# A change to a kernel

A Trainium2 kernel in Tile. Each change is traced through the code before it is run; then its result is given, and at the end why.

## The inputs

From the reference program:

~~~python
D_MODEL = 1024
BATCH = 1
SEQ = 512
DEPTH = 1
LN_EPS = 1e-5
RMS_EPS = 1e-6
GLA_HEADS = 4
GLA_DK = D_MODEL // 2
GLA_DV = D_MODEL
GLA_HK = GLA_DK // GLA_HEADS
GLA_HV = GLA_DV // GLA_HEADS
GLA_GATE_RANK = 16
GLA_TAU = 16.0
GLA_CHUNK = 64
MLA_HEADS = 8
MLA_Q_RANK = 384
MLA_KV_RANK = 256
MLA_NOPE = 128
MLA_ROPE = 64
MLA_V = 128
MLA_QK = MLA_NOPE + MLA_ROPE
ROPE_THETA = 10000.0
Q_BLOCK = 128
D_FF = 4 * D_MODEL
N_BRANCH = 2
DEEPNORM_ALPHA = (2.0 * DEPTH) ** 0.25
DEEPNORM_BETA = (8.0 * DEPTH) ** -0.25
IN_SPLITS = (GLA_DK, GLA_DK, GLA_DV, GLA_DV, GLA_GATE_RANK, MLA_Q_RANK, MLA_KV_RANK + MLA_ROPE, N_BRANCH * D_MODEL)
D_IN = sum(IN_SPLITS)
kernel_name = 'hybrid_gla_mla_deepnorm_block'
~~~

The reference program's inputs, by name, type and shape:

~~~text
x: float32 [1, 512, 1024]
positions: int32 [1, 512]
ln_in_g: float32 [1024]
ln_in_b: float32 [1024]
w_in: float32 [1, 1024, 5840]
w_gla_a2: float32 [1, 16, 512]
b_gla_a2: float32 [1, 512]
gla_norm_g: float32 [1, 1024]
w_o_gla: float32 [1, 1024, 1024]
q_a_norm_g: float32 [1, 384]
w_q_b: float32 [1, 384, 1536]
kv_a_norm_g: float32 [1, 256]
w_kv_b: float32 [1, 256, 2048]
w_o_mla: float32 [1, 1024, 1024]
b_gate: float32 [1, 2048]
w_out: float32 [1, 1024, 1024]
ln1_g: float32 [1, 1024]
ln1_b: float32 [1, 1024]
w_ff1: float32 [1, 1024, 4096]
w_ff2: float32 [1, 4096, 1024]
ln2_g: float32 [1, 1024]
ln2_b: float32 [1, 1024]
~~~

## The kernel

This version passes the check below. Parts that the changes do not touch are left out, as marked.

~~~python
import math
from contextlib import ExitStack
import numpy as np
import concourse.bass as bass
import concourse.tile as tile
from concourse import mybir
from concourse._compat import with_exitstack
F32 = mybir.dt.float32
F32R = mybir.dt.float32r
BF = mybir.dt.bfloat16
I32 = mybir.dt.int32
U8 = mybir.dt.uint8
AF = mybir.ActivationFunctionType
ALU = mybir.AluOpType
AX = mybir.AxisListType
P = 128
T = 512
D = 1024
NT = T // P
NK = D // P
LN_EPS = 1e-5
RMS_EPS = 1e-6
GH = 4
HV = 256
MH = 8
QR = 384
KVR = 256
NOPE = 128
ROPE = 64
HQ = NOPE + ROPE
DFF = 4 * D
ALPHA = 2.0 ** 0.25
C_Q, C_K, C_V, C_R, C_A, C_G = 0, 512, 1024, 2048, 3072, 3792
LAT = 720
LQ = 16
LKV = 400
LKR = 656
MAGIC = 12582912.0
# ... lines 39 to 41 left out
PI_F = float(np.nextafter(np.float32(math.pi), np.float32(0.0)))
LEVELS = (1, 2, 4, 8, 16, 32, 64)
PACK_A = P + 2 * NK
PACK_B = 3 + 2 + NK + GH + 2 * NK + 2 * NK + P + 32
@with_exitstack
def tile_hybrid_block(ctx: ExitStack, tc: tile.TileContext, I, out, dbg=None):
    nc = tc.nc
    dbg = dbg or {}
    consts = ctx.enter_context(tc.tile_pool(name="consts", bufs=1))
    pa = ctx.enter_context(tc.tile_pool(name="pa", bufs=32))
    pb = ctx.enter_context(tc.tile_pool(name="pb", bufs=22))
    sm = ctx.enter_context(tc.tile_pool(name="sm", bufs=4))
    pm = ctx.enter_context(tc.tile_pool(name="pm", bufs=4, space=bass.MemoryType.PSUM))
    px = ctx.enter_context(tc.tile_pool(name="px", bufs=4, space=bass.MemoryType.PSUM))
    uid = [0]
    def nm(s):
        uid[0] += 1
        return f"{s}_{uid[0]}"
    TAG_C = ('h0', 'qn', 'PT1', 'res', 'bc', 'T1', 'T2')
    TAG_W = {'wraw': 3, 'whi': 2, 'wlo': 2}
    def A(shape, dt=F32, n="a"):
        tag, bufs = ("C", 8) if n in TAG_C else (n, TAG_W[n]) if n in TAG_W else ("A", 24)
        return pa.tile(shape, dt, tag=tag, bufs=bufs, name=nm(n))
    def B(shape, dt=F32, n="b"):
        return pb.tile(shape, dt, tag="B", name=nm(n))
    def S(shape, dt=F32, n="s"):
        return sm.tile(shape, dt, tag=n, name=nm(n))
    def MM(n="mm"):
        return pm.tile([P, T], F32, tag="mm", name=nm(n))
    def PX(shape=(P, T), dt=F32, n="px"):
        return px.tile(list(shape), dt, tag="px", name=nm(n))
    def f(ap):
        return ap.bitcast(F32)
    act = nc.scalar.activation
    vtt = nc.vector.tensor_tensor
    vts = nc.vector.tensor_scalar
    stt = nc.vector.scalar_tensor_tensor
    gtt = nc.gpsimd.tensor_tensor
    mm = nc.tensor.matmul
    def bcast_row(name):
        t = A([P, D], F32, "bc")
        src = I[name]
        nc.scalar.dma_start(t, bass.AP(tensor=src.tensor, offset=src.offset, ap=[[0, P], [1, D]]))
        return t
    def split(src, hi, lo, scale=None):
        if scale is None:
            act(hi, src, AF.Copy)
            return vtt(lo, src, f(hi), op=ALU.subtract)
        else:
            act(hi, src, AF.Copy, scale=scale)
            return stt(lo, src, scale, f(hi), op0=ALU.mult, op1=ALU.subtract)
    ca = consts.tile([P, PACK_A], F32, name="ca")
    nc.scalar.dma_start(ca, I["c_pack_a"])
    xt = []
    def load_x(*tts):
        for tt in tts:
            t = A([P, D], F32, "x")
            for c in (slice(0, T), slice(T, D)) if tt == 0 else (slice(0, D),):
                nc.sync.dma_start(t[:, c], I["x"][tt * P:(tt + 1) * P, c])
            xt.append(t)
# ... lines 102 to 105 left out
    mhalf = consts.tile([P, 8], F32, name="mhalf")
    nc.vector.memset(mhalf, -0.5)
    identr = consts.tile([P, P], F32R, name="identr")
    identb = consts.tile([P, P], BF, name="identb")
    negb = consts.tile([P, P], BF, name="negb")
    stream = []
    st = {"dma": 0, "spl": 0, "gates": ()}
    DMA_AHEAD, SPLIT_AHEAD = 2, 1
    def plan(name, c0, n, k_lo=0, k_hi=None, heads=None, res=False, per=2):
        w = I[name]
        K = w.shape[0] // P
        k_hi = K if k_hi is None else k_hi
        idx = []
        for k0 in range(k_lo, k_hi, per):
            nk = min(per, k_hi - k0)
            if heads is None:
                src = w.rearrange("(k p) n -> p k n", p=P)
                dmas = [(slice(0, nk), src[:, k0:k0 + nk, c0:c0 + n], None)]
            else:
                hw, h0, nh = heads
                src = w.rearrange("(k p) (h c) -> p k h c", p=P, c=hw)
                cw = n // nh
                dmas = [(kk, src[:, k0 + kk, h0:h0 + nh, c0:c0 + cw], cw) for kk in range(nk)]
            idx.append(len(stream))
            stream.append({"dmas": dmas, "nk": nk, "n": n, "res": res})
        return {"idx": idx, "nk": k_hi - k_lo, "per": per}
    def pump(i):
        while st["dma"] < min(len(stream), i + 1 + DMA_AHEAD):
            e = stream[st["dma"]]
            st["dma"] += 1
            if "src" in e:
                continue
            raw = A([P, e["nk"], T * 2 // e["nk"]], F32, "wraw")
            for sl, src, cw in e["dmas"]:
                dst = raw[:, sl, :e["n"]]
                if cw is not None:
                    dst = dst.rearrange("p (h c) -> p h c", c=cw)
                nc.sync.dma_start(dst, src)
            e["raw"] = raw
        while st["spl"] < min(len(stream), i + 2 + SPLIT_AHEAD):
            e = stream[st["spl"]]
            if st["spl"] > i + e.get("ahead", SPLIT_AHEAD) and not e["res"]:
                break
            nk, n = e["nk"], e["n"]
            hi, lo = [A([P, nk, T * 2 // nk], F32R, w) for w in HOME["a" if e["res"] else e.get("home", "w")]]
            raw = e["src"]() if "src" in e else e.pop("raw")
            with ExitStack() as gates:
                for g in st["gates"]:
                    gates.enter_context(tc.issue_after(g.ins))
                st["ins"] = act(hi[:, :nk, :n], raw[:, :nk, :n], AF.Copy)
                vtt(lo[:, :nk, :n], raw[:, :nk, :n], f(hi[:, :nk, :n]), op=ALU.subtract)
            st["gates"] = ()
            e["w"] = (hi, lo)
            st["spl"] += 1
    def weights(pl, k):
        per = pl["per"]
        i = pl["idx"][k // per]
        pump(i)
        hi, lo = stream[i]["w"]
        return hi[:, k % per, :], lo[:, k % per, :]
    active = []
    def spawn(g):
        active.append(g)
        return g
    def step(g):
        try:
            next(g)
        except StopIteration:
            active.remove(g)
    WID = [2]
    def tick(width):
        for g in list(active[:width or WID[0]]):
            step(g)
    def finish(*gs):
        while any(g in active for g in gs):
            for g in list(active):
                if g in gs:
                    step(g)
    def part(x, i, c):
        return x[i][:, c] if isinstance(x, tuple) else x[:, i, c]
    def gemm_fm(pl, xs, n, evac, width=None, toks=slice(0, T), accs=None, guard=None):
        na = n // P
        accs = accs or [MM() for _ in range(na)]
        for k in range(pl["nk"]):
# ... lines 190 to 192 left out
            for a in range(na):
                c = slice(a * P, (a + 1) * P)
                o = accs[a][:, toks]
                mm(o, hi[:, c], xh, start=first, stop=False)
# ... lines 197 to 202 left out
        if evac is not None:
            for a in range(na):
                evac(a, accs[a])
                if a == na // 2 - 1:
                    pump(pl["idx"][-1] + 1)
        tick(width)
        return accs
    def gemm_tm(pls, xs, n, evac, width=None, tts=range(NT), guard=None, ks=None, accs=None, new=None, fine=False):
        accs = {} if accs is None else accs
        share = n <= 256 and len(pls) == 1 and len(tts) == NT
        nk = pls[0]["nk"]
        for k in ks or range(nk):
            ws = [weights(pl, k) for pl in pls]
            first, last = k == 0, k == nk - 1
            for tt in tts:
                c = slice(tt * P, (tt + 1) * P)
                xh, xl = xs[k][:, 0, c], xs[k][:, 1, c]
                for j, (hi, lo) in enumerate(ws):
                    if first:
                        if share and tt % 2:
                            accs[tt, j] = accs[tt - 1, j][:, 256:]
                        else:
                            accs[tt, j] = (new or MM)()
                    o = accs[tt, j][:, :n]
                    opens = first and not (share and tt % 2)
                    mm(o, xh, hi[:, :n], start=opens, stop=False, skip_group_check=share)
                    mm(o, xh, lo[:, :n], start=False, stop=False, skip_group_check=share)
                    mm(o, xl, hi[:, :n], start=False, stop=last, skip_group_check=share)
                if fine:
                    tick(width)
            if not last and not fine:
                tick(width)
        if evac is None:
# ... lines 236 to 238 left out
        todo = [(tt, j) for tt in tts for j in range(len(pls))]
        for i, (tt, j) in enumerate(todo):
            evac(tt, j, accs[tt, j])
            if i == len(todo) // 2 - 1:
                pump(pls[-1]["idx"][-1] + 1)
        tick(width)
    half = LAT // 2
    PL = {}
    for i in range(2):
        PL["lat", i] = plan("w_in", C_A + i * half, half, res=True)
    PL["q"] = plan("w_in", C_Q, T)
    PL["k"] = plan("w_in", C_K, T)
    for hp in range(2):
        PL["v", hp] = plan("w_in", C_V + hp * T, T)
        PL["r", hp] = plan("w_in", C_R + hp * T, T)
    def plan_qr(g):
        PL["qr", g] = plan("w_q_b", NOPE, 4 * ROPE, heads=(HQ, 4 * g, 4))
    for br in range(2):
        for mb in range(2):
            PL["g", br, mb] = plan("w_in", C_G + br * D + mb * T, T)
        plan_qr(br)
    def plan_pair(pr):
        PL["qn", pr] = plan("w_q_b", 0, 2 * P, heads=(HQ, 2 * pr, 2))
        PL["kn", pr] = plan("w_kv_b", 0, 2 * P, heads=(2 * P, 2 * pr, 2))
        PL["mv", pr] = plan("w_kv_b", P, 2 * P, heads=(2 * P, 2 * pr, 2))
    PL["yg", 0] = plan("w_o_gla", 0, T)
    plan_pair(0)
    PL["yg", 1] = plan("w_o_gla", T, T)
    plan_pair(1)
    plan_pair(2)
    plan_pair(3)
    for mb in range(2):
        PL["ym", mb] = plan("w_o_mla", mb * T, T)
    def plan_zip(key, specs):
        pls = [{"idx": [], "nk": 8, "per": 2} for _ in specs]
        for k0 in range(0, 8, 2):
            for j, (name, c0, kb, res) in enumerate(specs):
                pls[j]["idx"] += plan(name, c0, T, kb + k0, kb + k0 + 2, res=res)["idx"]
        PL[key] = pls
    plan_zip("out", [("w_out", 0, 0, True), ("w_out", T, 0, True)])
    FC = 4
    F1 = [((0, 4), (4, 2), (6, 2))] + [tuple((b, 2) for b in range(0, 8, 2))] * 3
    HOMES = "wwrawarawawawa"
    HOME = {"w": ("whi", "wlo"), "r": ("wraw", "wraw"), "a": ("xh", "xl")}
    WIN = (("11", 0, 0), ("21", 0, 1), ("11", 1, 0), ("21", 1, 1), ("T1", 0, 2), ("T1", 1, 2), ("T2", 0, 3), ("T2", 1, 3),
           ("22", 0, 5), ("22", 1, 5), ("T4", 0, 4), ("T4", 1, 4), ("T3", 0, 6), ("T3", 1, 6))
    fb = 0
    for ci in range(FC):
        nb = 8
        for b, w in F1[ci]:
            PL["f1", ci, b] = plan("w_ff1", (fb + b) * P, w * P, res=(ci == 0 and b == 0), per=8 // w)
        PL["f2", ci] = []
        for n, (op, hf, _) in enumerate(WIN):
            PL["f2", ci].append(len(stream))
            stream.append({"src": lambda q=(ci, op, hf): WQ[q], "nk": 2, "n": T, "res": False,
                           "ahead": 2, "home": "r" if ci == FC - 1 and n == 12 else HOMES[n]})
        fb += nb
    def ln_rows(src, dst, mv, on_act=False):
        bst = S([P, 2, 6], F32, "bst")
        for j in range(2):
            nc.vector.bn_stats(bst[:, j, :], src[:, j * T:(j + 1) * T])
        nc.vector.bn_aggr(mv, bst)
        vts(mv[:, 1:2], mv[:, 1:2], LN_EPS, None, op0=ALU.add)
        gtt(mv[:, 1:2], mv[:, 1:2], mhalf[:, 0:1], op=ALU.pow)
        if on_act:
            nmr = S([P, 1], F32, "nmr")
            stt(nmr, mv[:, 0:1], -1.0, mv[:, 1:2], op0=ALU.mult, op1=ALU.mult)
            act(dst, src, AF.Identity, scale=mv[:, 1:2], bias=nmr)
        else:
            vts(dst, src, mv[:, 0:1], mv[:, 1:2], op0=ALU.subtract, op1=ALU.mult)
    def ln_transpose(rows, g, b, outs, hf, alt=False, n="h0"):
        tk = slice(hf * 256, (hf + 1) * 256)
        for k in range(NK):
            if len(outs) <= k:
                outs.append(A([P, 2, T], F32R, n) if n == "h0" else (B([P, T], F32R, n), B([P, T], F32R, n)))
            p = MM() if alt and k in (4, 5) else PX()
            for i in range(2):
                nc.tensor.transpose(p[:, i * P:(i + 1) * P], rows[2 * hf + i][:, k * P:(k + 1) * P], ident)
            tmp = B([P, 256], F32, "lnt")
            hi, lo = part(outs[k], 0, tk), part(outs[k], 1, tk)
            ha = act(hi, p[:, :256], AF.Identity, scale=g[:, k:k + 1], bias=b[:, k:k + 1])
            if alt and k % 2:
                act(tmp, p[:, :256], AF.Identity, scale=g[:, k:k + 1], bias=b[:, k:k + 1])
            else:
                vts(tmp, p[:, :256], g[:, k:k + 1], b[:, k:k + 1], op0=ALU.mult, op1=ALU.add)
            hd = vtt(lo, tmp, f(hi), op=ALU.subtract)
            if n == "h1":
                st["ln"] = (ha, hd)
            yield hd
    mvin = consts.tile([P, NT, 2], F32, name="mvin")
    hT = []
    def ln_in0():
        for tt in range(2):
            ln_rows(xt[tt], xt[tt], mvin[:, tt, :], on_act=tt == 0)
        yield from ln_transpose(xt, g_in, b_in, hT, 0, alt=True)
    pump(-1)
    last_in = list(ln_in0())[3]
    act(identr, ident, AF.Copy)
    act(identb, ident, AF.Copy)
    cb = consts.tile([P, PACK_B], F32, name="cb")
    nc.scalar.dma_start(cb, I["c_pack_b"])
    cut = np.cumsum([0, 3, 2, NK, GH, 2 * NK, NK, NK, P, 32]).tolist()
    qag, kvg, glg, bga, bgt, ln1g, ln1b, neg, invf = [cb[:, cut[i]:cut[i + 1]] for i in range(9)]
    posi = consts.tile([P, NT], I32, name="posi")
    nc.scalar.dma_start(posi, I["positions"].rearrange("(t p) -> p t", p=P))
    lmask = consts.tile([P, len(LEVELS), 64], U8, name="lmask")
# ... lines 345 to 350 left out
    hbg = consts.tile([P, 2 * NK], F32, name="hbg")
    cs2 = consts.tile([P, NT, ROPE], F32, name="cs2")
    sn2 = consts.tile([P, NT, ROPE], F32, name="sn2")
    def prep():
        with tc.issue_after(last_in.ins):
            vts(hbg, bgt, 0.5, None, op0=ALU.mult)
            nc.vector.tensor_copy(negb, neg)
            nc.vector.tensor_copy(lmask, lmi)
        posf = consts.tile([P, NT], F32, name="posf")
        with tc.issue_after(last_in.ins):
            nc.vector.tensor_copy(posf, posi)
        ang = B([P, NT, 32], F32, "ang")
        for tt in range(NT):
# ... lines 364 to 366 left out
        for sh in (0.0, 0.25):
            kq = B([P, NT, 32], F32, "kq")
            vts(kq, ang, 1.0 / (2.0 * math.pi), sh, op0=ALU.mult, op1=ALU.add)
            vts(kq, kq, MAGIC, None, op0=ALU.add)
            vts(kq, kq, MAGIC, None, op0=ALU.subtract)
            r = B([P, NT, 32], F32, "rr")
            stt(r, kq, -TWO_PI_1, ang, op0=ALU.mult, op1=ALU.add)
            stt(r, kq, -TWO_PI_2, r, op0=ALU.mult, op1=ALU.add)
            stt(r, kq, -TWO_PI_3, r, op0=ALU.mult, op1=ALU.add)
            vts(r, r, sh * 2.0 * math.pi, PI_F, op0=ALU.add, op1=ALU.min)
            vts(r, r, -PI_F, None, op0=ALU.max)
            angs.append(r)
            yield
        act(sn2[:, :, 32:], angs[0], AF.Sin)
        act(cs2[:, :, :32], angs[1], AF.Sin)
        nc.vector.tensor_copy(cs2[:, :, 32:], cs2[:, :, :32])
        vts(sn2[:, :, :32], sn2[:, :, 32:], -1.0, None, op0=ALU.mult)
        yield
    def rope(src, cs, sn, dst, tmp, tmp2):
        vtt(tmp, src, cs, op=ALU.mult)
        vtt(tmp2[..., 0:32], src[..., 32:64], sn[..., 0:32], op=ALU.mult)
        vtt(tmp2[..., 32:64], src[..., 0:32], sn[..., 32:64], op=ALU.mult)
        gtt(dst, tmp, tmp2, op=ALU.add)
    lat = [None] * NT
    def ev_lat(i):
        def e(a, j, ps):
            if lat[a] is None:
                lat[a] = A([P, LAT], F32, "lat")
            if (a + i) % 2 == 0:
                nc.vector.tensor_copy(lat[a][:, i * half:(i + 1) * half], ps[:, :half])
            else:
                act(lat[a][:, i * half:(i + 1) * half], ps[:, :half], AF.Copy)
        return e
    QK = [None] * GH
    def ev_q(a, ps):
        QK[a] = A([P, 2, T], F32, "qk")
        act(QK[a][:, 1, :], ps, AF.Copy, scale=P ** -0.5)
    def ev_k(a, ps):
        nc.vector.tensor_copy(QK[a][:, 0, :], ps)
    qlT, ckT, GL, KKs = [], [], [], []
    aT = B([80, T], F32R, "aT")
    wa = B([80, T], F32R, "wa")
    def rms_T(c0, n, g, outs):
        ss = S([P, NT], F32, "ss")
        for tt in range(NT):
            j = B([P, T], F32, "sqj")
            with tc.issue_after(st["ins"].ins):
                act(j[:, :n], lat[tt][:, c0:c0 + n], AF.Square, accum_out=ss[:, tt:tt + 1])
        vts(ss, ss, 1.0 / n, RMS_EPS, op0=ALU.mult, op1=ALU.add)
        rs = S([P, NT], F32, "rs")
        gtt(rs, ss, mhalf[:, :NT], op=ALU.pow)
        yield
        for tt in range(NT):
            vts(lat[tt][:, c0:c0 + n], lat[tt][:, c0:c0 + n], rs[:, tt:tt + 1], None, op0=ALU.mult)
        yield
        for k in range(n // P):
            p = PX()
            for tt in range(NT):
                nc.tensor.transpose(p[:, tt * P:(tt + 1) * P], lat[tt][:, c0 + k * P:c0 + (k + 1) * P], ident)
# ... lines 426 to 430 left out
    def latents():
        p = PX()
        for tt in range(NT):
            nc.tensor.transpose(p[:16, tt * P:(tt + 1) * P], lat[tt][:, 0:16], ident)
        act(wa, wa2, AF.Copy)
        vtt(wa[64:80], wa2[64:80], f(wa[64:80]), op=ALU.subtract)
        act(aT, wa2, AF.Copy, scale=0.0)
        yield
        for i in (0, 2):
            act(aT[32 * i:32 * i + 16], p[:16, :], AF.Copy)
        at = B([16, T], F32, "at")
        vtt(at, p[:16, :], f(aT[0:16]), op=ALU.subtract)
        nc.vector.tensor_copy(aT[32:48], at)
        yield
        azs = []
        for h in range(GH):
            z = PX()
            mm(z, wa[:, h * P:(h + 1) * P], aT, start=True, stop=True)
            az = B([P, T], F32, "az")
            last = act(az, z, AF.Abs, bias=bga[:, h:h + 1])
            g = B([P, T], F32, "g")
            vts(g, z, bga[:, h:h + 1], 0.0, op0=ALU.add, op1=ALU.min)
            azs.append(az)
            GL.append(g)
# ... lines 455 to 464 left out
        for h in range(GH):
            gtt(GL[h], GL[h], azs[h], op=ALU.subtract)
        yield
    def latents2():
# ... lines 469 to 473 left out
        for tt in range(NT):
# ... lines 475 to 479 left out
        for i in range(2):
            act(krh[:, :, i, :], kr, AF.Copy)
        vtt(krl[:, :, 0, :], kr, f(krh[:, :, 0, :]), op=ALU.subtract)
        yield
        KK = A([P, 2, T], F32R, "KK")
        p = PX(dt=F32R)
        for tt in range(NT):
            nc.tensor.transpose(p[:, tt * P:(tt + 1) * P], krh[:, tt].rearrange("p a b -> p (a b)"), identr)
        act(KK[:, 0, :], f(p), AF.Copy)
        p = PX(dt=F32R)
        for tt in range(NT):
            nc.tensor.transpose(p[:, tt * P:(tt + 1) * P], krl[:, tt].rearrange("p a b -> p (a b)"), identr)
        yield
        act(KK[:, 1, :], f(p), AF.Copy)
        KKs.append(KK)
    def lr(t2, s):
        v = t2[:, 0, :]
        return bass.AP(tensor=v.tensor, offset=v.offset, ap=[v.ap[0], [2 * s, T // (2 * s)], [T + s, 2], [1, s]])
    def pairs(v, s):
        return v.rearrange("p (n two s) -> p n two s", two=2, s=s)
# ... lines 500 to 502 left out
    def proj_v(hp, guard=None):
        hs = (2 * hp, 2 * hp + 1)
        def e(a, j, ps):
            for i, h in enumerate(hs):
                if Vh[h] is None:
                    Vh[h] = (A([P, NT, HV], F32R, "vh"), A([P, NT, HV], F32R, "vl"))
                split(ps[:, i * HV:(i + 1) * HV], Vh[h][0][:, a, :], Vh[h][1][:, a, :])
        gemm_tm([PL["v", hp]], hT, T, e, guard=guard)
    def proj_r(hp):
        hs = (2 * hp, 2 * hp + 1)
        def e(a, j, ps):
            th = B([P, T], F32, "th")
            act(th, ps, AF.Tanh, scale=0.5)
            for i, h in enumerate(hs):
                if Rg[h] is None:
                    Rg[h] = A([P, NT, HV], F32, "rg")
                stt(Rg[h][:, a, :], th[:, i * HV:(i + 1) * HV], 1.0, ps[:, i * HV:(i + 1) * HV],
                    op0=ALU.add, op1=ALU.mult)
        gemm_tm([PL["r", hp]], hT, T, e)
    SS = [None] * GH
    def rows(s):
        return P - s if s >= 32 else P
    def gla_levels(h):
        qk = QK[h]
        QK[h] = None
        rp = A([P, 2, T], F32, "rp")
        nc.vector.tensor_copy(rp[:, 1, :], GL[h])
        nc.gpsimd.memset(rp[:, 0, :], 0.0)
        SD = B([P, NT, P], F32, "SD")
        SDf = SD.rearrange("p t i -> p (t i)")
        s128 = s256 = None
        def advance(s):
            Rv, Pv = pairs(rp[:, 0, :], s), pairs(rp[:, 1, :], s)
            n = T // (2 * s)
            gtt(Rv[:, :, 0, :], Rv[:, :, 0, :], Pv[:, :, 1, s - 1:s].to_broadcast([P, n, s]), op=ALU.add)
            gtt(Pv[:, :, 1, :], Pv[:, :, 1, :], Pv[:, :, 0, s - 1:s].to_broadcast([P, n, s]), op=ALU.add)
        def vec(s):
            E = B([P, T], F32, "E")
            act(pairs(E, s), lr(rp, s), AF.Exp, scale=1.0 / 16.0)
            M = B([P, T], F32, "M")
            vtt(pairs(M, s), pairs(E, s), lr(qk, s), op=ALU.mult)
            if s < 256:
                advance(s)
            return M
        def take(s, p):
            nonlocal s128, s256
            if s <= 64:
                n, m = 64 // s, rows(s)
                mk = lmask[:m, LEVELS.index(s), :].rearrange("p (n s) -> p n s", s=s)
                nc.vector.copy_predicated(
                    SDf[:m].rearrange("p (t n two s) -> p t n two s", t=NT, two=2, s=s)[:, :, :, 1, :],
                    mk[:, None].to_broadcast([m, NT, n, s]),
                    p[:m, :256].rearrange("p (t n s) -> p t n s", t=NT, s=s))
            elif s == 128:
                s128 = B([P, 2, 2, P], F32R, "s128")
                split(p[:, :256].rearrange("p (a b) -> p a b", b=P), s128[:, 0], s128[:, 1])
            else:
                s256 = A([P, 2, 2, 2 * P], F32R, "s256")
                split(p.rearrange("p (a b) -> p a b", b=256), s256[:, 0], s256[:, 1])
# ... lines 562 to 564 left out
        for i in range(2):
            t2 = slice(2 * i * P, 2 * (i + 1) * P)
            act(xs[i][:, :, :P], qk[:, 1, t2].rearrange("p (t i) -> p t i", i=P), AF.Copy)
            vtt(xs[i][:, :, P:], q1[:, 2 * i:2 * i + 2, :],
                qk[:, 1, t2].rearrange("p (t n two) -> p t n two", t=2, two=2)[:, :, :, 1], op=ALU.mult)
        advance(1)
        yield
        px1 = []
        for i in range(2):
            p = PX()
            for t in range(2):
                c = slice((2 * i + t) * P, (2 * i + t + 1) * P)
                mm(p[:, t * 192:(t + 1) * 192], qk[:, 0, c], xs[i][:, t, :], start=True, stop=True)
            px1.append(p)
        s = 2
        M = vec(2)
        yield
        for i, p in enumerate(px1):
            pt = p[:, :384].rearrange("p (t c) -> p t c", c=192)
            d = SD[:, 2 * i:2 * i + 2, :]
# ... lines 585 to 588 left out
        while s < T:
# ... lines 590 to 606 left out
            if s < T:
                M = vec(s)
# ... lines 609 to 615 left out
    def gla_out(h):
# ... lines 617 to 619 left out
        def blk(j, i, w):
            if i == j:
                return sd[:, w, i, :]
            if j // 2 == i // 2:
                return s128[:, w, j // 2, :]
            return s256[:, w, j, (i - 2) * P:(i - 1) * P]
# ... lines 626 to 628 left out
        for i in range(NT):
# ... lines 630 to 638 left out
            if i >= 1:
                yield
        vts(ss, ss, 4.0 / HV, 4.0 * RMS_EPS, op0=ALU.mult, op1=ALU.add)
        rs = S([P, NT], F32, "grs")
        gtt(rs, ss, mhalf[:, :NT], op=ALU.pow)
# ... lines 644 to 649 left out
        for kk in range(2):
            k = 2 * h + kk
            p = PX()
            for tt in range(NT):
                nc.tensor.transpose(p[:, tt * P:(tt + 1) * P], og[tt // 2][:, tt % 2, kk * P:(kk + 1) * P], ident)
# ... lines 655 to 659 left out
    STAG = 3
    QS = [None] * MH
    scale = HQ ** -0.5
    def mla_qr(g):
        qst = []
        def ev_qr(a, j, ps):
            src = ps[:, :4 * ROPE].rearrange("p (h c) -> p h c", c=ROPE)
            csb = cs2[:, a, None, :].to_broadcast([P, 4, ROPE])
            snb = sn2[:, a, None, :].to_broadcast([P, 4, ROPE])
            t1 = B([P, 4, ROPE], F32, "rt1")
            t2 = B([P, 4, ROPE], F32, "rt2")
            rope(src, csb, snb, t1, t1, t2)
            q2 = B([P, 4, 2, ROPE], F32R, "q2")
            split(t1, q2[:, :, 0, :], q2[:, :, 1, :], scale=scale)
            qst.append(q2)
        gemm_tm([PL["qr", g]], qlT, 4 * ROPE, ev_qr)
        def tr():
            for h in range(4):
                p = PX(dt=F32R)
                for tt in range(NT):
                    nc.tensor.transpose(p[:, tt * P:(tt + 1) * P], qst[tt][:, h].rearrange("p a b -> p (a b)"), identr)
                yield
                q = B([P, T], F32R, "QS")
                act(q, f(p), AF.Copy)
                QS[4 * g + h] = q
# ... lines 685 to 689 left out
        def ev_v(a, j, ps):
            t = B([P, 2, 256], F32R, "mv")
            split(ps[:, :256], t[:, 0, :], t[:, 1, :])
            vt[a] = t
        def ev_n(dst, sc):
            def e(a, ps):
                dst[a] = A([P, 2, T], F32R, "qn")
                split(ps, dst[a][:, 0, :], dst[a][:, 1, :], scale=sc)
            return e
# ... lines 699 to 702 left out
    def mla_head(h, hl, qn, kn, vt):
        for _ in range((0 if h == MH - 1 else STAG) * hl):
            yield
        KK, qs = KKs[0], QS[h]
        Ps = []
        P02 = B([P, T], F32, "P02")
        for i in range(NT):
            n = P * (i + 1)
            nn = max(n, 2 * P)
            c = slice(i * P, (i + 1) * P)
            p = PX()
            o = p[:, :nn]
            mm(o, qn[:, 0, c], kn[:, 0, :nn], start=True, stop=False)
# ... lines 716 to 720 left out
            mx = S([P, 1], F32, "mx")
            nc.vector.tensor_reduce(mx, p[:, :n], axis=AX.X, op=ALU.max, negate=True)
            Pm = P02[:, :P] if i == 0 else P02[:, P:] if i == 2 else B([P, T], F32, "Pm")
            sme = S([P, 1], F32, "sme")
            act(Pm[:, :n], p[:, :n], AF.Exp, bias=mx, accum_out=sme)
            nc.vector.reciprocal(sme, sme)
            vts(Pm[:, :n], Pm[:, :n], sme, None, op0=ALU.mult)
            Ps.append(Pm)
            if i != 0:
                yield
        PT = [A([P, 2, T], F32R, "PT0"), A([P, 2, T], F32R, "PT1"), B([P, 2, 256], F32R, "PT2")]
        plan_t = ([(i, 0, i) for i in range(4)], [(i - 1, 1, i) for i in range(1, 4)] + [(3, 3, 3)],
                  [(i - 2, 2, i) for i in range(2, 4)])
        for b, (pl, pt) in enumerate(zip(plan_t, PT)):
            n = len(pl) * P
            p = PX()
            for cc, j, i in pl:
                nc.tensor.transpose(p[:, cc * P:(cc + 1) * P], Ps[i][:, j * P:(j + 1) * P], ident)
# ... lines 739 to 742 left out
        while vt[NT - 1] is None:
            yield
        o = PX()
        for j in range(NT):
            c = slice(hl * P, (hl + 1) * P)
            vh, vl = vt[j][:, 0, c], vt[j][:, 1, c]
            if j == 0:
                ph, pl, od = PT0[:, 0, :], PT0[:, 1, :], o
            elif j == 1:
                ph, pl, od = PT1[:, 0, :384], PT1[:, 1, :384], o[:, 128:]
            elif j == 2:
                ph, pl, od = PT2[:, 0, :], PT2[:, 1, :], o[:, 256:]
            else:
                ph, pl, od = PT1[:, 0, 384:], PT1[:, 1, 384:], o[:, 384:]
            mm(od, vh, ph, start=j == 0, stop=False)
            mm(od, vh, pl, start=False, stop=False)
            mm(od, vl, ph, start=False, stop=j == NT - 1)
        yield
        om = A([P, 2, T], F32R, "omT")
        st["om"] = split(o, om[:, 0, :], om[:, 1, :])
        omT[h] = om
    def ln_in1():
        for i in range(4):
            if i == 0:
                load_x(2)
            if i == 2:
                load_x(3)
            yield
        with tc.issue_after(last_in.ins):
            for tt in (2, 3):
                ln_rows(xt[tt], xt[tt], mvin[:, tt, :])
        yield
        yield from ln_transpose(xt, g_in, b_in, hT, 1, alt=False)
    t_ln1 = spawn(ln_in1())
    t_prep = None
    for hf in range(2):
# ... lines 779 to 789 left out
    def lane_levels():
        for h in range(GH):
            yield from gla_levels(h)
            lv[h] = True
    def lane_out():
        for h in range(GH):
            yield from gla_out(h)
    t_lv, t_out = spawn(lane_levels()), spawn(lane_out())
    def levels_upto(h):
        while not lv[h]:
            step(t_lv)
# ... lines 801 to 810 left out
            def ev_g(a, ps):
                m = mb * 4 + a
                if gt[m] is None:
                    gt[m] = A([P, 2, T], F32, "gt")
                act(gt[m][:, br, :], ps, AF.Tanh, scale=0.5, bias=hbg[:, br * NK + m:br * NK + m + 1])
# ... lines 816 to 818 left out
    def y_gla(mb):
        def ev_y(a, ps):
            g = gt[mb * 4 + a]
            stt(g[:, 0, :], g[:, 0, :], 1.0, ps, op0=ALU.add, op1=ALU.mult)
        gemm_fm(PL["yg", mb], ogT, T, ev_y)
    mT = []
    def y_mla(mb, guard=None):
        def ev_y2(a, ps):
            g = gt[mb * 4 + a]
            stt(g[:, 1, :], g[:, 1, :], 1.0, ps, op0=ALU.add, op1=ALU.mult)
            vtt(g[:, 0, :], g[:, 0, :], g[:, 1, :], op=ALU.add)
            m = A([P, 2, T], F32R, "mT")
            st["om"] = split(g[:, 0, :], m[:, 0, :], m[:, 1, :], scale=0.5)
            mT.append(m)
        gemm_fm(PL["ym", mb], omT_lazy, T, ev_y2, guard=guard)
    class Lazy:
        def __getitem__(self, h):
            while omT[h] is None:
                tick(2)
            return omT[h]
# ... lines 839 to 847 left out
    mv(lambda: finish(*t0))
    t2, mv = mla_pair(2)
    mv(lambda: finish(*t1))
    t3, mv = mla_pair(3)
    mv(lambda: finish(*t2))
    y_mla(0)
    res = []
    def residual():
        for tt in range(NT):
            t = A([P, D], F32, "res")
            nc.sync.dma_start(t, I["x"][tt * P:(tt + 1) * P, :])
            res.append(t)
            yield
        bg, bb = bcast_row("ln_in_g"), bcast_row("ln_in_b")
        yield
        act(bg, bg, AF.Copy, scale=ALPHA)
# ... lines 864 to 867 left out
        for tt in range(NT):
            t = res[tt]
            with tc.issue_after(st["om"].ins):
                stt(t, t, mvin[:, tt, 0:1], bg, op0=ALU.subtract, op1=ALU.mult)
                stt(t, t, mvin[:, tt, 1:2], bb, op0=ALU.mult, op1=ALU.add)
            yield
    def ev_res(a, j, ps):
        vtt(res[a][:, j * T:(j + 1) * T], ps, res[a][:, j * T:(j + 1) * T], op=ALU.add)
    acc01 = {}
    t_res = spawn(residual())
    def out_early():
        gemm_tm(PL["out"], mT, T, None, tts=(0, 1), ks=range(4), accs=acc01, new=PX)
    y_mla(1, out_early)
    h1T = []
    def ln1(hf):
        for tt in (2 * hf, 2 * hf + 1):
            mv = S([P, 2], F32, "mv")
            ln_rows(res[tt], res[tt], mv)
        yield
        for k, _ in enumerate(ln_transpose(res, ln1g, ln1b, h1T, hf, n="h1")):
            if k % 2:
                yield
    gemm_tm(PL["out"], mT, T, ev_res, tts=(0, 1), ks=range(4, NK), accs=acc01)
    finish(t_res)
    t_ln = spawn(ln1(0))
    gemm_tm(PL["out"], mT, T, ev_res, tts=(2, 3), fine=True)
    finish(t_ln)
    st["gates"] = st["ln"]
    t_ln = spawn(ln1(1))
    accs = gemm_fm(PL["f1", 0, 0], h1T, T, None, toks=slice(0, 256))
    finish(t_ln)
    def residual1():
        bg, bb = bcast_row("ln1_g"), bcast_row("ln1_b")
        yield
        with tc.issue_after(st["ln"][1].ins):
            vts(bg, bg, ALPHA, None, op0=ALU.mult)
            vts(bb, bb, ALPHA, None, op0=ALU.mult)
            vtt(res[0], res[0], bg, op=ALU.mult)
        yield
        for tt in range(NT):
            if tt:
                vtt(res[tt], res[tt], bg, op=ALU.mult)
            vtt(res[tt], res[tt], bb, op=ALU.add)
            yield
    def ln2(tt, bst=None):
        mv = S([P, 2], F32, "mv")
        r = res[tt]
        if bst is None:
            bst = S([P, 2, 6], F32, "bst")
            for j in range(2):
                nc.vector.bn_stats(bst[:, j, :], r[:, j * T:(j + 1) * T])
        nc.vector.bn_aggr(mv, bst)
        vts(mv[:, 1:2], mv[:, 1:2], LN_EPS, None, op0=ALU.add)
        gtt(mv[:, 1:2], mv[:, 1:2], mhalf[:, 0:1], op=ALU.pow)
        if tt < 3:
            nmr = S([P, 1], F32, "nmr")
            stt(nmr, mv[:, 0:1], -1.0, mv[:, 1:2], op0=ALU.mult, op1=ALU.mult)
        for j in range(2):
            c = slice(j * T, (j + 1) * T)
            if tt < 3:
                act(r[:, c], r[:, c], AF.Identity, scale=mv[:, 1:2], bias=nmr)
                vtt(r[:, c], r[:, c], gb[0][:, c], op=ALU.mult)
                gtt(r[:, c], r[:, c], gb[1][:, c], op=ALU.add)
            else:
                stt(r[:, c], r[:, c], mv[:, 0:1], gb[0][:, c], op0=ALU.subtract, op1=ALU.mult)
                stt(r[:, c], r[:, c], mv[:, 1:2], gb[1][:, c], op0=ALU.mult, op1=ALU.add)
            nc.sync.dma_start(out[tt * P:(tt + 1) * P, c], r[:, c])
        yield
    def win_load(ci):
        w2 = I["w_ff2"].rearrange("(k p) n -> p k n", p=P)
        for op, i, j in (("12", 0, 1), ("11", 0, 0), ("22", 1, 1), ("21", 1, 0)):
            for hf in range(2):
                t = A([P, 2, T], F32, "wq")
                k0 = 8 * ci + 4 * hf + i
                nc.gpsimd.dma_start(t, w2[:, k0:k0 + 3:2, j * T:(j + 1) * T])
                WQ[ci, op, hf] = t
    def win_sums(ci):
        def held(*a, **kw):
            with ExitStack() as gates:
                if "ev" in st:
                    gates.enter_context(tc.issue_after(st["ev"].ins))
                vtt(*a, **kw)
        for hf in range(2):
            q12 = WQ.pop((ci, "12", hf))
            t1 = WQ[ci, "T1", hf] = A([P, 2, T], F32, "T1")
            held(t1, q12, WQ[ci, "11", hf], op=ALU.subtract)
            yield
            held(q12, WQ[ci, "22", hf], q12, op=ALU.subtract)
            WQ[ci, "T3", hf] = q12
            yield
            t2 = WQ[ci, "T2", hf] = A([P, 2, T], F32, "T2")
            held(t2, q12, WQ[ci, "11", hf], op=ALU.add)
            yield
    def win_hid(R, ops):
        a11, a12, a21, a22 = R[:, 0, :256], R[:, 1, :256], R[:, 0, 256:], R[:, 1, 256:]
        X = A([P, 4, 256], F32, "hx")
        vtt(X[:, 0], a21, a22, op=ALU.add)
        vtt(X[:, 1], X[:, 0], a11, op=ALU.subtract)
        yield
        vtt(X[:, 2], a12, X[:, 1], op=ALU.subtract)
        vtt(X[:, 3], a11, a21, op=ALU.subtract)
        yield
        xh, xl = A([P, 4, 256], F32R, "xh"), A([P, 4, 256], F32R, "xl")
        split(X, xh, xl)
        yield
        t = B([P, 2, 256], F32R, "a22")
        split(a22, t[:, 0], t[:, 1])
        ops[2], ops[3], ops[5], ops[6] = [(xh[:, i], xl[:, i]) for i in range(4)]
        ops[4] = (t[:, 0], t[:, 1])
        yield
    def win_f2(ci, hid):
        bank = {}
        end = ci == FC - 1
        def product(n, pp, t, cols=slice(0, T), new=None):
            op, hf, ph = WIN[n]
            hi, lo = stream[PL["f2", ci][n]]["w"]
            key = ({3: 0, 6: 0, 5: 2}.get(ph, ph), t)
            opens = key not in bank
            if opens:
                bank[key] = (PX if key[0] < 2 else MM)()
            o, c = bank[key], slice(t * P, (t + 1) * P)
            if new is not None:
                o, opens = new, hf == 0 and pp == 0
            while ph not in hid[2 * hf + pp]:
                tick(4)
            xh, xl = hid[2 * hf + pp][ph]
            mm(o, xh[:, c], hi[:, pp, cols], start=opens, stop=False, skip_group_check=True)
            mm(o, xh[:, c], lo[:, pp, cols], start=False, stop=False, skip_group_check=True)
            mm(o, xl[:, c], hi[:, pp, cols], start=False, stop=hf == 1 and pp == 1, skip_group_check=True)
            return o
        for n, (op, hf, ph) in enumerate(WIN[:8] if end else WIN):
            pump(PL["f2", ci][n])
            for pp in range(2):
                for t in range(2):
                    product(n, pp, t)
                tick(4)
            if n in (5, 6):
                t2, q21 = WT.pop((ci, n - 5))
                vtt(t2, t2, q21, op=ALU.subtract)
                WQ[ci, "T4", n - 5] = t2
            if end and n == 6:
                gb.extend([bcast_row("ln2_g"), bcast_row("ln2_b")])
            if hf == 1:
                for t in range(2):
                    o = bank[{3: 0, 6: 0, 5: 2}.get(ph, ph), t]
                    e = B([P, T], F32, "ev")
                    st["ev"] = act(e, o, AF.Copy, scale=-1.0 if ph == 4 else 1.0)
                    for tt, j in (((0, 0),), ((0, 0),), ((2, 1),), ((0, 1),), ((2, 0),), ((0, 1),), ((2, 0), (2, 1)))[ph]:
                        nc.gpsimd.dma_start(res[tt + t][:, j * T:(j + 1) * T], e, accum_op=ALU.add)
            if n == 9 and not end:
                win_load(ci + 1)
        if not end:
            return
        pump(PL["f2", ci][13])
        def tile_product(ns, t, c0=0, w=T, new=None):
            for n in ns:
                for pp in range(2):
                    o = product(n, pp, t, slice(c0, c0 + w), new)
                    tick(4)
            return o
        for t in range(2):
            o = tile_product((8, 9), t)
            vtt(res[t][:, T:], res[t][:, T:], o, op=ALU.add)
            spawn(ln2(t))
        bst = S([P, 4, 6], F32, "bst4")
        for t in range(2):
            r = res[2 + t]
            o = tile_product((12, 13), t)
            for j in (1, 0):
                vtt(r[:, j * T:(j + 1) * T], r[:, j * T:(j + 1) * T], o, op=ALU.add)
            if t == 0:
                o = tile_product((10, 11), t)
                vtt(r[:, :T], r[:, :T], o, op=ALU.subtract)
                spawn(ln2(2))
                continue
            for j in range(2):
                nc.vector.bn_stats(bst[:, 2 + j, :], r[:, T + j * 256:T + (j + 1) * 256])
            for j in range(2):
                c = slice(j * 256, (j + 1) * 256)
                o = tile_product((10, 11), t, j * 256, 256, PX()[:, :256])
                vtt(r[:, c], r[:, c], o, op=ALU.subtract)
                nc.vector.bn_stats(bst[:, j, :], r[:, c])
        finish(spawn(ln2(3, bst)))
    gb = []
    WQ, WT = {}, {}
    for ci in range(FC):
        nb = 8
        hid = []
        if ci == 0:
            win_load(0)
        def ev_h(a, ps):
            r = B([P, T], F32, "relu")
            act(r, ps, AF.Relu)
            if a % 2 == 0:
                hid.append({"R": A([P, 2, T], F32, "hr")})
            ops = hid[-1]
            R = ops["R"]
            act(R[:, a % 2, :], r, AF.Square)
            if a % 2:
                h1 = A([P, 2, 2, 256], F32R, "h1p")
                split(R[:, :, :256], h1[:, 0], h1[:, 1])
                ops[0], ops[1] = [(h1[:, 0, i], h1[:, 1, i]) for i in range(2)]
                spawn(win_hid(R, ops))
        for b, w in F1[ci]:
            if ci == 0 and b == 0:
                gemm_fm(PL["f1", ci, b], h1T, T, ev_h, toks=slice(256, T), accs=accs)
                t_r1 = spawn(residual1())
            else:
                gemm_fm(PL["f1", ci, b], h1T, w * P, ev_h, width=2)
            if b == 0:
                t_ws = spawn(win_sums(ci))
        if ci == 0:
            finish(t_r1)
        finish(t_ws)
        for hf in range(2):
            WT[ci, hf] = (WQ[ci, "T2", hf], WQ[ci, "21", hf])
        win_f2(ci, hid)
_FLAT = {
    'x': (T, D), 'positions': (T,), 'ln_in_g': (D,), 'ln_in_b': (D,), 'w_in': (D, 5840), 'w_gla_a2': (16, 512),
    'w_o_gla': (D, D), 'w_q_b': (QR, MH * HQ), 'w_kv_b': (KVR, MH * 256), 'w_o_mla': (D, D), 'w_out': (D, D),
    'ln1_g': (D,), 'ln1_b': (D,), 'w_ff1': (D, DFF), 'w_ff2': (DFF, D), 'ln2_g': (D,), 'ln2_b': (D,),
}
def _host(inputs):
    arrays = {n: np.ascontiguousarray(np.asarray(inputs[n]).reshape(s)) for n, s in _FLAT.items()}
    def cols(name):
        return np.asarray(inputs[name]).reshape(-1, P).T
    e = np.arange(0, ROPE, 2, dtype=np.float32) / np.float32(ROPE)
# ... lines 1095 to 1097 left out
    lm = np.zeros((P, len(LEVELS), 64), np.int32)
    for li, s in enumerate(LEVELS):
        right = i.reshape(-1, 2, s)[:, 1, :].reshape(-1)
        lm[:, li] = (i[:, None] // (2 * s) == right[None, :] // (2 * s)) & ((i[:, None] // s) % 2 == 0)
# ... lines 1102 to 1108 left out
def kernel(**inputs):
# ... lines 1110 to 1114 left out
    for name, a in _host(inputs).items():
        arrays[f"in_{name}_dram"] = a
        aps[name] = nc.dram_tensor(f"in_{name}_dram", a.shape, mybir.dt.from_np(a.dtype), kind="ExternalInput").ap()
    o = nc.dram_tensor("out_0_dram", (T, D), F32, kind="ExternalOutput").ap()
# ... lines 1119 to 1123 left out
~~~

## The check

Each version is built for the chip and then run in the instruction-level simulator with its race detector on. The run must end, and the outputs must be finite and agree with the reference within bounds. A version can fail by a data race, a semaphore race, a deadlock, NaN or inf, wrong values, a read of memory that it has not written, or a refusal by the build. The simulator fills memory that was never written with NaN and refuses most reads of bytes that still belong to an earlier tile. Tile gives a tile its slot at its first write; tiles of one tag take their slots in the order in which the code first writes them, while other ready work may be reordered; a deadlock over slots is found when the kernel is built.

## Change 1, to the kernel above

~~~diff
--- before.py
+++ after.py
@@ -291,7 +291,7 @@
         for n, (op, hf, _) in enumerate(WIN):
             PL["f2", ci].append(len(stream))
             stream.append({"src": lambda q=(ci, op, hf): WQ[q], "nk": 2, "n": T, "res": False,
-                           "ahead": 2, "home": "r" if ci == FC - 1 and n == 12 else HOMES[n]})
+                           "ahead": 2, "home": (HOMES if ci < FC - 1 else "wwrawarawaaaaa")[n]})
         fb += nb
     def ln_rows(src, dst, mv, on_act=False):
         bst = S([P, 2, 6], F32, "bst")
@@ -919,12 +919,13 @@
         nc.vector.bn_aggr(mv, bst)
         vts(mv[:, 1:2], mv[:, 1:2], LN_EPS, None, op0=ALU.add)
         gtt(mv[:, 1:2], mv[:, 1:2], mhalf[:, 0:1], op=ALU.pow)
-        if tt < 3:
+        on_act = tt == 1
+        if on_act:
             nmr = S([P, 1], F32, "nmr")
             stt(nmr, mv[:, 0:1], -1.0, mv[:, 1:2], op0=ALU.mult, op1=ALU.mult)
         for j in range(2):
             c = slice(j * T, (j + 1) * T)
-            if tt < 3:
+            if on_act:
                 act(r[:, c], r[:, c], AF.Identity, scale=mv[:, 1:2], bias=nmr)
                 vtt(r[:, c], r[:, c], gb[0][:, c], op=ALU.mult)
                 gtt(r[:, c], r[:, c], gb[1][:, c], op=ALU.add)
@@ -995,18 +996,18 @@
             mm(o, xh[:, c], lo[:, pp, cols], start=False, stop=False, skip_group_check=True)
             mm(o, xl[:, c], hi[:, pp, cols], start=False, stop=hf == 1 and pp == 1, skip_group_check=True)
             return o
-        for n, (op, hf, ph) in enumerate(WIN[:8] if end else WIN):
+        def make_t4(hf):
+            t2, q21 = WT.pop((ci, hf))
+            vtt(t2, t2, q21, op=ALU.subtract)
+            WQ[ci, "T4", hf] = t2
+        for n, (op, hf, ph) in enumerate(WIN[:4] if end else WIN):
             pump(PL["f2", ci][n])
             for pp in range(2):
                 for t in range(2):
                     product(n, pp, t)
                 tick(4)
             if n in (5, 6):
-                t2, q21 = WT.pop((ci, n - 5))
-                vtt(t2, t2, q21, op=ALU.subtract)
-                WQ[ci, "T4", n - 5] = t2
-            if end and n == 6:
-                gb.extend([bcast_row("ln2_g"), bcast_row("ln2_b")])
+                make_t4(n - 5)
             if hf == 1:
                 for t in range(2):
                     o = bank[{3: 0, 6: 0, 5: 2}.get(ph, ph), t]
@@ -1018,35 +1019,43 @@
                 win_load(ci + 1)
         if not end:
             return
-        pump(PL["f2", ci][13])
         def tile_product(ns, t, c0=0, w=T, new=None):
             for n in ns:
+                pump(PL["f2", ci][n])
                 for pp in range(2):
                     o = product(n, pp, t, slice(c0, c0 + w), new)
                     tick(4)
             return o
+        def into(tt, j, o, op=ALU.add):
+            r = res[tt][:, j * T:(j + 1) * T]
+            vtt(r, r, o, op=op)
         for t in range(2):
+            o = tile_product((4, 5), t)
+            into(2 + t, 1, o)
+            if t == 0:
+                gb.extend([bcast_row("ln2_g"), bcast_row("ln2_b")])
+            o = tile_product((6, 7), t)
+            into(t, 1, o)
+            if t == 0:
+                make_t4(0)
+                make_t4(1)
             o = tile_product((8, 9), t)
-            vtt(res[t][:, T:], res[t][:, T:], o, op=ALU.add)
+            into(t, 1, o)
             spawn(ln2(t))
-        bst = S([P, 4, 6], F32, "bst4")
-        for t in range(2):
-            r = res[2 + t]
             o = tile_product((12, 13), t)
-            for j in (1, 0):
-                vtt(r[:, j * T:(j + 1) * T], r[:, j * T:(j + 1) * T], o, op=ALU.add)
+            into(2 + t, 1, o)
+            into(2 + t, 0, o)
             if t == 0:
-                o = tile_product((10, 11), t)
-                vtt(r[:, :T], r[:, :T], o, op=ALU.subtract)
+                into(2, 0, tile_product((10, 11), t), ALU.subtract)
                 spawn(ln2(2))
-                continue
-            for j in range(2):
-                nc.vector.bn_stats(bst[:, 2 + j, :], r[:, T + j * 256:T + (j + 1) * 256])
-            for j in range(2):
-                c = slice(j * 256, (j + 1) * 256)
-                o = tile_product((10, 11), t, j * 256, 256, PX()[:, :256])
-                vtt(r[:, c], r[:, c], o, op=ALU.subtract)
-                nc.vector.bn_stats(bst[:, j, :], r[:, c])
+        r, bst = res[3], S([P, 4, 6], F32, "bst4")
+        for j in range(2):
+            nc.vector.bn_stats(bst[:, 2 + j, :], r[:, T + j * 256:T + (j + 1) * 256])
+        for j in range(2):
+            c = slice(j * 256, (j + 1) * 256)
+            o = tile_product((10, 11), 1, j * 256, 256, PX()[:, :256])
+            vtt(r[:, c], r[:, c], o, op=ALU.subtract)
+            nc.vector.bn_stats(bst[:, j, :], r[:, c])
         finish(spawn(ln2(3, bst)))
     gb = []
     WQ, WT = {}, {}
~~~

### Trace

1. The hunks, in order.
 - Chunk `ci == 3` gets homes "wwrawarawaaaaa": entries 10 and 12 move to pool tag A.
 - `ln2` uses the ScalarE path only for `tt == 1`.
 - `make_t4(hf)` replaces the inline T4 code. The end chunk's common loop shrinks to `WIN[:4]`, and `gb.extend` leaves it.
 - `tile_product` pumps each n, and `into` adds PSUM into `res`.
 - The tail runs (4,5), (6,7), (8,9), (12,13), (10,11) for t=0 and then t=1, the last one in halves for t=1. It touches px/pm banks, tags C, A, whi, wlo, wraw, and `WQ`/`WT`.

2. Home string. Both strings hold 14 characters. New homes by n: 0 w, 1 w, 2 r, 3 a, 4 w, 5 a, 6 r, 7 a, 8 w, 9 to 13 a. Every n of `WIN` has an entry.

3. Does each split find its `WQ` source? `pump(i)` splits entries through i+2. The loop ends with pump(3), so through 5. In the tail pump(4) splits 6, pump(5) splits 7, pump(6) splits 8 and pump(7) splits 9. `make_t4(0)` and `make_t4(1)` follow, then pump(8) splits 10 from `WQ[3,"T4",0]` and pump(9) splits 11. The names exist by then. pump(12) splits 12 and 13 from T3, set in `win_sums`. Later pumps find `st["spl"]` at `len(stream)` and do nothing. `make_t4` overwrites T2 in place, and T2's readers, splits 6 and 7, are traced before it. For chunks 0 to 2 it is called at n = 5 and 6 as before: T2,0 was split at pump(4) and T2,1 at pump(5).

4. Weights now live until t=1. Can whi/wlo (2 slots each) hold them? Entries 0 and 1 fill both. Entry 4, split at pump(2), takes entry 0's slot after its products. Entry 8, split at pump(6), takes entry 1's. Nothing further asks for a w home, so 4 and 8 stay. Had 10 kept home w, it would have waited on entry 4, whose t=1 products come later; the new string avoids that.

5. wraw (3 slots). Entry 2 takes two. Entry 6, at pump(4), takes the third plus one of entry 2's, whose products all lie in the `WIN[:4]` loop. Entry 6 then stays, with no later request.

6. Tag A, 24 slots, is the tight one. `h1p` serves ph 0 and 1 only, so its four tiles end with product n=3. After that: xh/xl of four pairs 8, T3 2, "22" 2, "21" 2, making 14. Entries 5 and 7 bring it to 18. Split 8 releases one "22" tile. Entry 9 makes 19 while its source is still held, then that source goes: 18. `make_t4` releases both "21": 16. Entry 10 makes 18, entry 11 makes 20, entry 12 makes 22. Its T3 source goes, then entry 13 makes 23. Even with no T3 released it is 24, so it fits.

7. Can hx/hr tiles still occupy A there? `win_hid` has five resumptions before its last yield, and each of the first four entries brings tick(4) twice. `while ph not in hid[...]` forces the rest by the first ph 2 products. Up to entry 5's split the code is as before. At entry 5 the count is h1p 4 + 14 + entries 3 and 5, which is 22. Any hx or hr still held there ends in generator steps, and neither homes nor order up to there are altered. Growth starts only after these tiles are finished.

8. Tag C, 8 slots: res 4, T1 2, T2 2. `gb.extend` wants two slots for `bc`. Both T1 tiles were last read by splits 4 and 5, at pump(2) and pump(3), before the `bc` writes. T2 lives on as T4: 4 + 2 + 2 = 8. `gb` is filled before the first `spawn(ln2(0))`, so `gb[0]` exists.

9. PSUM accumulation. Keys map 3 and 6 to 0 and 5 to 2. For t=0, bank (0,0) holds P0 from the loop. Entries 6,7 add P3, read into (0,1), and 12,13 add P6, read into (2,0) and (2,1). Bank (2,0) opens at entry 4 with `start` for P2, is read into (2,1), then 8,9 add P5, read into (0,1). The old destination table gives ph2 (2,1), ph3 (0,1), ph5 (0,1), ph6 both, ph4 (2,0) negated. All match the `into` calls, with `ALU.subtract` for ph4. t=1 uses its own banks in the same order. The Trainium skill's "PSUM — Partial Sum Buffer" allows a synchronised read mid-group and says VectorE leaves the written bits alone, so a later start=False product still adds.

10. Are those mid-group reads ordered against the next matmuls? `into` reads the same PSUM tile that the next product writes, so Tile places the wait both ways. VectorE takes one PSUM input and one SBUF input, which that page permits.

11. Banks. px: (0,0), (0,1), (1,0), (1,1) fill 4. The (1,t) tiles end with their `ev` copies at n=3, and (0,0) ends at 12,13 for t=0. The two `PX()` halves therefore find slots. pm: (2,0), (2,1), (4,0) are written; (4,1) is created but never written, and a slot comes only at first write. In the halves `opens` is true only at n=10, pp=0, so n=11 and pp=1 accumulate on it.

12. Is any `res` tile normalised too early? (0,0) and (1,0) get P0 and P1 by accumulate DMAs at n=2 and 3, both t, traced before. (t,1) is complete after 8,9, then `ln2(t)`. res[2] is complete after the ph4 subtract, then `ln2(2)`. res[3]'s upper half is final after 12,13, before `bn_stats` into `bst[:, 2+j]`; the lower quarters follow their subtracts. All four statistics rows are written before `bn_aggr`. The accumulate DMAs and the VectorE adds name the same tiles, so Tile adds completion waits where ranges overlap.

13. `ln2` branches. `nmr` is written and read under the same `on_act`. The `stt` path for tt 0 and 2 computes (r-mean)*g, then *rstd + b, the same value. `ln2(0)`, `ln2(2)` and `ln2(1)` are each stepped by a later `tick(4)`, so no output row is left unwritten. `ln2(3, bst)` is finished explicitly.

14. Left out: parts of `gemm_fm` and `gemm_tm`. The altered tail does not rest on them.

15. Weighing. No fault was found. The riskiest new access is entry 13's pair of A slots, taken while entries 5 to 12 still await t=1. It is closed by the count of 23 of 24, which rests on `h1p` ending in the `WIN[:4]` loop and on `make_t4` freeing "21" before pump(8). The forecast is that the version passes.

Verdict before the run: it passes the check (chance of passing: 90 in 100).

### Result

The version passed the check.

## Why change 1 passed

A near version deadlocked:

~~~text
DeadlockException: Deadlock detected!
Tile whi_1520_7741 (needed by I-7743, InstActivation from kernel.py::155) is waiting for a slot of tag 'whi' of pool 'pa' (bufs=2); all of that tag's slots are held by whi_1501_7648, whi_1516_7718.
If the tiles on a line above must be live at the same time, raise bufs= for their tag or give some of them another tag.
  line 1128, in kernel: with _tile.TileContext(nc, schedule_with_timeline_sim=True) as tc:
~~~

From that version to this one:

~~~diff
--- before.py
+++ after.py
@@ -292,5 +292,5 @@
             PL["f2", ci].append(len(stream))
             stream.append({"src": lambda q=(ci, op, hf): WQ[q], "nk": 2, "n": T, "res": False,
-                           "ahead": 2, "home": "r" if ci == FC - 1 and n == 12 else HOMES[n]})
+                           "ahead": 2, "home": (HOMES if ci < FC - 1 else "wwrawarawaaaaa")[n]})
         fb += nb
     def ln_rows(src, dst, mv, on_act=False):
~~~

The change reorders the last chunk so that t=0 runs entries 4 to 13 before t=1 starts. Entries 4 and 8 have home w and still owe their t=1 products, so from `pump` of entry 6 onward they hold both `whi` and both `wlo` slots.

In the near version `HOMES[10]` is `w`. Entry 10 is split at the pump for entry 8 and asks for a third `whi`. Its t=0 products first write the `mm` tile (4,0), which in the code comes before t=1's (4, 5) first write the `mm` tile (2,1), where t=1's (8, 9) add too; tiles of one tag keep that order, so neither holder can be released. That matches the message: a `whi` tile needed by the `InstActivation` of the split, with bufs=2 and both slots held. The two holders are likely entries 4 and 8; the message prints only their tile names.

The string `"wwrawarawaaaaa"` sends entry 10 to `xh`/`xl`, tag A. It also moves entry 12 off `wraw`.

Tag A takes the extra four tiles. With `h1p` finished and both "21" tiles freed by `make_t4`, the recount peaks at 23 of 24.

The rule comes from the code's tags and the message.

On a chip. No chip run of this version is shown, and a pass in the simulator leaves that open.

The trace in hindsight. The forecast was right. Step 4 decided it: it named the wait that the near version met. Steps 5 and 6 recount correctly: `wraw` ends with entry 6 on two slots, and tag A goes 14, 18, 17, 19, 18, 16, 18, 20, 22, 21, 23.

Step 7 is false in "five resumptions before its last yield": `win_hid` has four yields, so four resumptions reach the last one and a fifth ends it. The eight ticks of the first four entries still cover that.

The pass settles the doubts on slots in tags A and C, and on the mid-group PSUM reads in the simulator. Step 14 names left-out lines; the finding does not rest on them.

To carry over. When a loop is turned so that one half finishes all weights before the other starts, count for each tag the weights that still owe products to the second half, and check that no later weight needed by the first half asks for a slot they hold.
